# A change to a kernel

A Trainium2 kernel in Tile. Each change is traced through the code before it is run; then its result is given, and at the end why.

## The inputs

From the reference program:

~~~python
D_MODEL = 1024
BATCH = 1
SEQ = 1024
DEPTH = 1
RET_HEADS = 4
RET_HEAD_DIM = 128
RET_WIDTH = RET_HEADS * RET_HEAD_DIM
RET_CHUNK = 128
ROPE_BASE = 10000.0
SGU_GROUPS = 4
SGU_GROUP_DIM = 128
SGU_WIDTH = SGU_GROUPS * SGU_GROUP_DIM
SGU_CHUNK = 128
MIX_WIDTH = RET_WIDTH + SGU_WIDTH
PROJ_WIDTH = 4 * RET_WIDTH + 2 * SGU_WIDTH
D_FF = 2816
CONV_WIDTH = 3
EPS = 1e-6
kernel_name = "hymba_style_retention_sgu_convffn"
_first_inputs = setup_inputs
_narrow_inputs = setup_inputs
_drawn_inputs = setup_inputs
def setup_inputs(seed: int = 0) -> dict:
    key = jax.random.key(seed)
    ks = jax.random.split(key, 16)
    f32 = jnp.float32
    nrm = lambda k, shape, scale: jax.random.normal(k, shape, f32) * scale
    return {
        "x": nrm(ks[0], (BATCH, SEQ, D_MODEL), 1.0),
        "mix_norm_g": 1.0 + nrm(ks[1], (DEPTH, D_MODEL), 0.01),
        "w_in": nrm(ks[2], (DEPTH, D_MODEL, PROJ_WIDTH), D_MODEL ** -0.5),
        "ret_norm_g": 1.0 + nrm(ks[3], (DEPTH, RET_WIDTH), 0.01),
        "sgu_ln_g": 1.0 + nrm(ks[4], (DEPTH, SGU_GROUPS, SGU_GROUP_DIM), 0.01),
        "sgu_ln_b": nrm(ks[5], (DEPTH, SGU_GROUPS, SGU_GROUP_DIM), 0.01),
        "sgu_w_s": nrm(ks[6], (DEPTH, SGU_GROUPS, SGU_CHUNK, SGU_CHUNK), SGU_CHUNK ** -0.5),
        "sgu_b_s": 1.0 + nrm(ks[7], (DEPTH, SGU_GROUPS, SGU_CHUNK), 0.01),
        "w_out": nrm(ks[8], (DEPTH, MIX_WIDTH, D_MODEL), MIX_WIDTH ** -0.5),
        "ffn_norm_g": 1.0 + nrm(ks[9], (DEPTH, D_MODEL), 0.01),
        "w_up": nrm(ks[10], (DEPTH, D_MODEL, 2 * D_FF), D_MODEL ** -0.5),
        "conv_w": nrm(ks[11], (DEPTH, CONV_WIDTH, 2 * D_FF), CONV_WIDTH ** -0.5),
        "conv_b": nrm(ks[12], (DEPTH, 2 * D_FF), 0.01),
        "w_down": nrm(ks[13], (DEPTH, D_FF, D_MODEL), D_FF ** -0.5),
        "final_norm_g": 1.0 + nrm(ks[14], (D_MODEL,), 0.01),
    }
def setup_inputs(seed=0):
    import zlib
    import numpy as np
    out = dict(_first_inputs(seed))
    spreads = {}
    factors = {'mix_norm_g': 5.241,
     'ret_norm_g': 8.0,
     'sgu_ln_g': 8.0,
     'sgu_ln_b': 8.0,
     'sgu_b_s': 8.0,
     'ffn_norm_g': 8.0,
     'conv_b': 8.0,
     'final_norm_g': 5.738}
    for name, (base, spread) in spreads.items():
        noise = np.random.default_rng([zlib.crc32(name.encode()), seed]).standard_normal(out[name].shape)
        drawn = base * np.exp(spread * noise) if base else spread * noise
        out[name] = __import__('jax').numpy.asarray(drawn.astype(out[name].dtype))
    for name, factor in factors.items():
        out[name] = (out[name] * factor).astype(out[name].dtype)
    return out
def setup_inputs(seed=0):
    out = dict(_narrow_inputs(seed))
    wider = {'ret_norm_g': 8.2,
     'sgu_ln_g': 11.4,
     'sgu_ln_b': 10.43,
     'sgu_b_s': 8.06,
     'ffn_norm_g': 5.55,
     'conv_b': 5.52,
     'final_norm_g': 6.42}
    for name, times in wider.items():
        mean = out[name].mean()
        out[name] = (mean + times * (out[name] - mean)).astype(out[name].dtype)
    return out
def setup_inputs(seed=0):
    import zlib
    import numpy as np
    out = dict(_drawn_inputs(seed))
    spreads = {}
    factors = {}
    for name, (base, spread) in spreads.items():
        noise = np.random.default_rng([zlib.crc32(name.encode()), seed]).standard_normal(out[name].shape)
        drawn = base * np.exp(spread * noise) if base else spread * noise
        out[name] = __import__('jax').numpy.asarray(drawn.astype(out[name].dtype))
    for name, factor in factors.items():
        out[name] = (out[name] * factor).astype(out[name].dtype)
    return out
~~~

## The kernel

This version passes the check below. Lines that stand in the diff are not repeated here, as marked.

~~~python
import math
from contextlib import ExitStack
import numpy as np
import concourse.bass as bass
import concourse.tile as tile
from concourse import mybir
from concourse._compat import with_exitstack
F32 = mybir.dt.float32
F32R = mybir.dt.float32r
AF = mybir.ActivationFunctionType
ALU = mybir.AluOpType
P = 128
D = 1024
S = 1024
KT = D // P
NCH = S // P
NH = 4
NG = 4
FF = 2816
FT = FF // P
# ... lines 21 to 27 stand in the diff
    inv = np.power(10000.0, -np.arange(half) / half).astype(f)
    ang = (np.arange(S, dtype=f)[:, None] * inv[None, :]).astype(f)
    cos, sin = np.cos(ang).astype(f), np.sin(ang).astype(f)
    cosT = np.concatenate([cos.T, cos.T], 0)
    sinT = np.concatenate([sin.T, -sin.T], 0)
    lg = np.log(f(1.0) - np.power(f(2.0), f(-5.0) - np.arange(NH, dtype=f))).astype(f)
    pos = np.arange(P, dtype=f)
    diff = pos[None, :] - pos[:, None]
    scale = f(P ** -0.5)
    dm = np.where(diff[None] >= 0, np.exp(lg[:, None, None] * np.maximum(diff, f(0))[None]), f(0)).astype(f)
    maskT = (dm * scale).transpose(1, 0, 2)
    kdec = (np.exp(lg[:, None] * (f(P) - f(1) - pos)[None]).astype(f) * scale).T
    qdec = np.exp(lg[:, None] * (pos + f(1))[None]).astype(f)
# ... lines 41 to 49 stand in the diff
        "cdec": [float(c) for c in cdec],
    }
HC = host_constants()
VEC = {"g1": (0, 8), "g2": (8, 8), "gf": (16, 8), "gr": (24, 4), "lng": (28, 4), "kdec": (32, 4), "cw": (36, 132), "cb": (168, 44)}
NVEC = 212
@with_exitstack
# ... lines 56 to 84 stand in the diff
        wl = wp.tile([P, 8, P], F32R, tag="wl", name=name + "l")
        nc.scalar.activation(wh[:, :n], src, AF.Copy)
# ... lines 87 to 103 stand in the diff
        n = len(r)
# ... lines 105 to 339 stand in the diff
                nc.scalar.activation(sq, y, AF.Square)
            else:
                t = H(f"xq{th}{n}")
                nc.scalar.activation(t, y, AF.Square)
# ... lines 344 to 422 stand in the diff
        nc.vector.tensor_tensor(a, a, b, ALU.mult)
# ... lines 424 to 437 stand in the diff
                    x2[n] = U(f"x2{n}")
# ... lines 439 to 464 stand in the diff
    a = {k: np.asarray(v) for k, v in inputs.items()}
    c = np.ascontiguousarray
    def cols(w, kt):
        j = w.shape[1] // P
        return c(w.reshape(kt, P, j, P).transpose(1, 2, 0, 3))
    def per_part(v):
        return v.reshape(-1, P).T
    x = a["x"][0]
    vec = np.concatenate([
        per_part(a["mix_norm_g"][0]), per_part(a["ffn_norm_g"][0]), per_part(a["final_norm_g"]),
        per_part(a["ret_norm_g"][0]), per_part(a["sgu_ln_g"][0]), HC["kdec"],
        per_part(a["conv_w"][0]), per_part(a["conv_b"][0])], axis=1)
    arrays = {
        "xT": c(x.T.reshape(KT, P, S).transpose(1, 0, 2)),
        "xN": c(x.reshape(NCH, P, D).transpose(1, 0, 2)),
        "w_in": cols(a["w_in"][0], KT),
        "w_out": cols(a["w_out"][0], KT),
        "w_up": cols(a["w_up"][0], KT),
        "w_down": cols(a["w_down"][0], FT),
        "vec": c(vec),
# ... lines 485 to 491 stand in the diff
    out = nc.dram_tensor("out_0", (P, KT, S), F32, kind="ExternalOutput").ap()
    with tile.TileContext(nc, schedule_with_timeline_sim=True) as tc:
        decoder_layer(tc, io, out)
    r = run_bass_kernel_spmd(nc, [{f"in_{k}": v for k, v in arrays.items()}], core_ids=[0])
    o = r.results[0]["out_0"]
    return c(o.transpose(2, 1, 0).reshape(1, S, D))
~~~

## The check

Each version is built for the chip and then run in the instruction-level simulator with its race detector on. The run must end, and the outputs must be finite and agree with the reference within bounds. A version can fail by a data race, a semaphore race, a deadlock, NaN or inf, wrong values, a read of memory that it has not written, or a refusal by the build. The simulator fills memory that was never written with NaN and refuses most reads of bytes that still belong to an earlier tile. Tile gives a tile its slot at its first write; tiles of one tag take their slots in the order in which the code first writes them, while other ready work may be reordered; a deadlock over slots is found when the kernel is built.

## Change 1, to the kernel above

~~~diff
--- before.py
+++ after.py
@@ -21,7 +21,7 @@
 HALF = 512
 EPS = 1e-6
 PAIR = (P, 2, HALF)
-CHUNKS = [(0, 6), (6, 12), (12, 17), (17, 22)]
+CHUNKS = [(0, 6), (6, 12), (12, 18), (18, 22)]
 def host_constants():
     f = np.float32
     half = P // 2
@@ -41,9 +41,8 @@
     cdec = np.exp(lg * f(P)).astype(f)
     tri = (pos[:, None] <= pos[None, :]).astype(f)
     return {
+        "mq": np.ascontiguousarray(np.stack([maskT, np.broadcast_to(qdec[None], (P, NH, P))], 2).astype(f)),
         "rope": np.ascontiguousarray(np.stack([cosT, sinT], 1).astype(f)),
-        "maskT": np.ascontiguousarray(maskT.astype(f)),
-        "qdec": np.ascontiguousarray(np.broadcast_to(qdec[None], (P, NH, P)).astype(f)),
         "kdec": np.ascontiguousarray(kdec.astype(f)),
         "tri": tri,
         "ident": np.eye(P, dtype=f),
@@ -56,29 +55,34 @@
 def decoder_layer(ctx, tc, io, out):
     nc = tc.nc
     cp = ctx.enter_context(tc.tile_pool(name="cp", bufs=1))
-    up = ctx.enter_context(tc.tile_pool(name="up", bufs=35))
-    hp = ctx.enter_context(tc.tile_pool(name="hp", bufs=5))
-    wp = ctx.enter_context(tc.tile_pool(name="wp", bufs=4))
+    up = ctx.enter_context(tc.tile_pool(name="up", bufs=38))
+    hp = ctx.enter_context(tc.tile_pool(name="hp", bufs=4))
+    wp = ctx.enter_context(tc.tile_pool(name="wp", bufs=3))
     sp = ctx.enter_context(tc.tile_pool(name="sp", bufs=2))
     pp = ctx.enter_context(tc.tile_pool(name="pp", bufs=4, space=bass.MemoryType.PSUM))
     dp = ctx.enter_context(tc.tile_pool(name="dp", bufs=1, space=bass.MemoryType.DRAM))
     def U(name, dt=F32, shape=(P, 1024)):
         return up.tile(list(shape), dt, tag="u", name=name)
-    def H(name, dt=F32, shape=(P, 512)):
-        return hp.tile(list(shape), dt, tag="h", name=name)
+    def H(name, shape=(P, 512)):
+        return hp.tile(list(shape), F32, tag="h", name=name)
     def A(name):
-        return pp.tile([P, HALF], F32, tag="acc", name=name)
+        return pp.tile([P, HALF], F32, tag="acc", name=name, bufs=5)
     def M(name, shape=(P, 512)):
-        return pp.tile(list(shape), F32, tag="sm", name=name)
+        return pp.tile(list(shape), F32, tag="sm", name=name, bufs=3)
+    def W(name):
+        return wp.tile([P, 8, P], F32, tag="w", name=name, bufs=4)
     vec = cp.tile([P, NVEC], F32, name="vec")
     ident = cp.tile([P, P], F32, name="ident")
     ones = cp.tile([P, P], F32, name="ones")
+    tri = cp.tile([P, P], F32, name="tri")
     epst = cp.tile([P, 1], F32, name="epst")
     mhalf = cp.tile([P, 8], F32, name="mhalf")
+    rc1 = cp.tile([P, 8], F32, name="rc1")
     def V(key, j=None):
         o, n = VEC[key]
         return vec[:, o:o + n] if j is None else vec[:, o + j:o + j + 1]
     hs = lambda t, h: t[:, h * HALF:(h + 1) * HALF]
+    cut = lambda n: slice(n * P, (n + 1) * P)
     def split_w(src, name):
         n = src.shape[1]
         wh = wp.tile([P, 8, P], F32R, tag="wh", name=name + "h")
@@ -87,17 +91,13 @@
         nc.vector.tensor_tensor(wl[:, :n], src, wh[:, :n].bitcast(F32), ALU.subtract)
         return wh, wl
     def load_w(src, name, n=KT):
-        w = wp.tile([P, 8, P], F32, tag="w", name=name, bufs=5)
+        w = W(name)
         nc.sync.dma_start(w[:, :n], src)
         return split_w(w[:, :n], name)
-    def split(src, name, g=None):
+    def split(src, name):
         h, l = U(name + "h", F32R, src.shape), U(name + "l", F32R, src.shape)
-        if g is None:
-            nc.scalar.activation(h, src, AF.Copy)
-            nc.vector.tensor_tensor(l, src, h.bitcast(F32), ALU.subtract)
-        else:
-            nc.scalar.activation(h, src, AF.Identity, scale=g)
-            nc.vector.scalar_tensor_tensor(l, src, g, h.bitcast(F32), ALU.mult, ALU.subtract)
+        nc.scalar.activation(h, src, AF.Copy)
+        nc.vector.tensor_tensor(l, src, h.bitcast(F32), ALU.subtract)
         return h, l
     def mm(ps, w, r):
         wh, wl = w
@@ -105,235 +105,298 @@
         for k in range(n):
             rh, rl = r[k]
             for t, (a, b) in enumerate(((wh, rh), (wh, rl), (wl, rh))):
-                nc.tensor.matmul(ps, a[:, k], b, start=(k == 0 and t == 0), stop=(k == n - 1 and t == 2))
-    def halves(r, half):
-        return [(hs(h, half), hs(l, half)) for h, l in r]
-    def pairs(r):
-        return [(h[:, m], l[:, m]) for h, l in r for m in range(2)]
-    def project(src, r, name, w=None):
-        if w is None:
-            w = load_w(src, name)
+                a = a[k] if isinstance(a, list) else a[:, k]
+                nc.tensor.matmul(ps, a, b, start=(k == 0 and t == 0), stop=(k == n - 1 and t == 2))
+    def product(ps, w, o, r, start):
+        wh, wl = w
+        for k in range(4):
+            rh, rl = r[k // 2]
+            for t, (a, b) in enumerate(((wh, rh), (wh, rl), (wl, rh))):
+                nc.tensor.matmul(ps, a[:, o + k], b[:, k % 2], start=(start and k == 0 and t == 0), stop=(k == 3 and t == 2), skip_group_check=not start)
+    def steps(ws, R, name, res):
+        wa, wb = ws
+        sub = lambda o, a, b, op=ALU.subtract: nc.vector.tensor_tensor(o, a, b, op)
+        La = split_w(wa, name + "a")
+        yield
+        X, Z = A(name + "X"), A(name + "Z")
+        ra, rb = U(name + "ra"), U(name + "rb")
+        res += [ra, rb]
+        p1 = H(name + "p1")
+        product(X, La, 0, R["R11"], True)
+        nc.scalar.activation(p1, X, AF.Copy)
+        product(Z, La, 4, R["R21"], True)
+        sub(hs(ra, 0), Z, p1, ALU.add)
+        yield
+        s12 = W(name + "s")
+        sub(s12[:, :4], wb[:, :4], wb[:, 4:], ALU.add)
+        sub(s12[:, 4:], s12[:, :4], wa[:, :4])
+        Ls = split_w(s12, name + "b")
+        yield
+        Y = A(name + "Y")
+        p5, u2 = H(name + "p5"), H(name + "u2")
+        product(Y, Ls, 0, R["T1"], True)
+        nc.scalar.activation(p5, Y, AF.Copy)
+        yield
+        product(X, Ls, 4, R["T2"], False)
+        nc.scalar.activation(u2, X, AF.Copy)
+        yield
+        s34 = W(name + "t")
+        sub(s34[:, 4:], wa[:, 4:], s12[:, 4:])
+        sub(s34[:, :4], wa[:, :4], wb[:, :4])
+        Lt = split_w(s34, name + "c")
+        yield
+        product(Y, Lt, 4, R["R22"], False)
+        sub(hs(ra, 1), Y, u2, ALU.add)
+        yield
+        product(X, Lt, 0, R["T3"], False)
+        sub(hs(rb, 1), X, p5, ALU.add)
+        yield
+        Lb = split_w(wb[:, 4:], name + "d")
+        yield
+        product(X, Lb, 0, R["T4"], False)
+        nc.scalar.activation(hs(rb, 0), X, AF.Copy)
+        yield
+    def load_pair(srcs, name, tile=W):
+        ws = [tile(f"{name}w{j}") for j in range(2)]
+        for w, src in zip(ws, srcs):
+            nc.sync.dma_start(w, src)
+        return ws
+    def unit(srcs, R, name):
         res = []
-        for half in range(2):
-            ps = A(f"{name}p{half}")
-            mm(ps, w, pairs(r[half]))
-            res.append(ps)
+        for _ in steps(load_pair(srcs, name), R, name, res):
+            pass
         return res
-    wv, wk = [wp.tile([P, 8, P], F32, tag="w", name=f"w{j}0", bufs=5) for j in range(2)]
+    def first_units(blocks, ws, names):
+        r11, r21, r12, r22 = blocks
+        R = {}
+        res = [[], []]
+        g = [steps(w, R, n, r) for w, n, r in zip(ws, names, res)]
+        def both():
+            for x in g:
+                next(x)
+        def block(key, parts):
+            R[key] = [split(p, f"{key}{j}") for j, p in enumerate(parts)]
+        def sub(eng, o, a, b):
+            for j in range(2):
+                eng.tensor_tensor(o[j], a[j], b[j], ALU.subtract)
+        block("R11", r11)
+        both()
+        block("R21", r21)
+        both()
+        sub(nc.vector, r11, r12, r11)
+        block("T1", r11)
+        sub(nc.gpsimd, r12, r22, r12)
+        both()
+        both()
+        sub(nc.vector, r11, r22, r11)
+        block("T2", r11)
+        both()
+        block("R22", r22)
+        both()
+        both()
+        sub(nc.gpsimd, r21, r21, r11)
+        block("T3", r12)
+        both()
+        block("T4", r21)
+        both()
+        both()
+        return R, res
+    ws0 = [[W("wk0"), W("wq0")], [U("wv0", F32, (P, 8, P)), U("wg0", F32, (P, 8, P))]]
     raw = [[U(f"x{half}{j}", F32, PAIR) for j in range(4)] for half in range(2)]
     xn = [U(f"xn{n}") for n in range(NCH)]
     rope = [U("cosR"), U("sinR")]
-    mq = U("mq", F32, (P, 2, NH, P))
-    with tc.manual_schedule(engines={mybir.EngineType.SP}):
-        nc.sync.dma_start(vec, io["vec"])
-        nc.sync.dma_start(wv, io["w_in"][:, 8])
-        for half in range(2):
-            for j in range(4):
-                nc.sync.dma_start(raw[half][j], io["xT"][:, 2 * j:2 * j + 2, half * HALF:(half + 1) * HALF])
-            if half == 0:
-                nc.sync.dma_start(wk, io["w_in"][:, 4])
-        for n in range(NCH):
-            nc.sync.dma_start(xn[n], io["xN"][:, n])
-        nc.sync.dma_start(ident, io["ident"])
-        for j in range(2):
-            nc.sync.dma_start(rope[j], io["rope"][:, j])
-        nc.sync.dma_start(mq[:, 0], io["maskT"])
-        nc.sync.dma_start(mq[:, 1], io["qdec"])
-    with tc.manual_schedule(engines={mybir.EngineType.Activation, mybir.EngineType.DVE}):
-        first = [split_w(wv, "wv0")]
-        x = [[], []]
-        for half in range(2):
-            for j in range(4):
-                r = raw[half][j]
-                h, l = U(f"x{half}{j}h", F32R, PAIR), U(f"x{half}{j}l", F32R, PAIR)
-                for m in range(2):
-                    g = V("g1", 2 * j + m)
-                    nc.scalar.activation(h[:, m], r[:, m], AF.Identity, scale=g)
-                    nc.vector.scalar_tensor_tensor(l[:, m], r[:, m], g, h[:, m].bitcast(F32), ALU.mult, ALU.subtract)
-                x[half].append((h, l))
-            if half == 0:
-                first.append(split_w(wk, "wk0"))
     nc.vector.memset(ones, 1.0)
     nc.vector.memset(epst, EPS)
     nc.vector.memset(mhalf, -0.5)
-    def rstd_columns(ss, name):
+    with tc.manual_schedule(engines={mybir.EngineType.SP}):
+        def ldx(half, j):
+            nc.sync.dma_start(raw[half][j], io["xT"][:, 2 * j:2 * j + 2, half * HALF:(half + 1) * HALF])
+        def ldw(u, m, j):
+            nc.sync.dma_start(ws0[u][m], io["w_in"][:, j])
+        nc.sync.dma_start(vec, io["vec"])
+        ldx(0, 0)
+        ldw(0, 0, 4)
+        ldx(0, 1)
+        ldx(0, 2)
+        ldx(0, 3)
+        ldw(1, 0, 8)
+        ldx(1, 0)
+        ldx(1, 1)
+        ldw(0, 1, 0)
+        ldx(1, 2)
+        ldx(1, 3)
+        ldw(1, 1, 12)
+        nc.sync.dma_start(ident, io["ident"])
+        for n in range(NCH):
+            nc.sync.dma_start(xn[n], io["xN"][:, n])
+        for j in range(2):
+            nc.sync.dma_start(rope[j], io["rope"][:, j])
+        nc.sync.dma_start(tri, io["tri"])
+    for half in range(2):
+        for j in range(4):
+            for m in range(2):
+                r = raw[half][j][:, m]
+                if half == 0:
+                    nc.vector.tensor_scalar(r, r, V("g1", 2 * j + m), None, ALU.mult)
+                else:
+                    nc.scalar.activation(r, r, AF.Identity, scale=V("g1", 2 * j + m))
+    R, early = first_units([raw[0][:2], raw[0][2:], raw[1][:2], raw[1][2:]], ws0, ["A0", "B0"])
+    def rstd_columns(ss, width, name):
+        n = ss.shape[1]
         ms = sp.tile([P, 8], F32, tag="ms", name=name + "ms")
-        nc.vector.tensor_scalar(ms, ss, 1.0 / D, EPS, ALU.mult, ALU.add)
+        nc.vector.tensor_scalar(ms[:, :n], ss, 1.0 / width, EPS, ALU.mult, ALU.add)
         rc = sp.tile([P, 8], F32, tag="rc", name=name + "rc")
-        nc.gpsimd.tensor_tensor(rc, ms, mhalf, ALU.pow)
+        nc.gpsimd.tensor_tensor(rc[:, :n], ms[:, :n], mhalf[:, :n], ALU.pow)
         return rc
-    def spread(rc, dst, name):
-        dg = U(name + "dg", F32, (P, 8, P))
-        nc.vector.tensor_tensor(dg, ident.unsqueeze(1).to_broadcast([P, 8, P]), rc.unsqueeze(2).to_broadcast([P, 8, P]), ALU.mult)
-        for half in range(2):
-            ps = M(f"{name}bc{half}")
-            nc.tensor.matmul(ps, ones, dg[:, half * 4:(half + 1) * 4], start=True, stop=True)
-            nc.scalar.activation(hs(dst, half), ps, AF.Copy)
     ss1 = sp.tile([P, 8], F32, tag="ss", name="ss1")
     for n in range(NCH):
         nc.scalar.activation(xn[n], xn[n], AF.Square, accum_out=ss1[:, n:n + 1])
-    rc1 = cp.tile([P, 8], F32, name="rc1")
-    nc.vector.tensor_copy(rc1, rstd_columns(ss1, "r1"))
+    nc.vector.tensor_copy(rc1, rstd_columns(ss1, D, "r1"))
     rb1 = U("rb1")
-    spread(rc1, rb1, "r1")
+    dg = U("dg", F32, (P, 8, P))
+    nc.vector.tensor_tensor(dg, ident.unsqueeze(1).to_broadcast([P, 8, P]), rc1.unsqueeze(2).to_broadcast([P, 8, P]), ALU.mult)
+    for half in range(2):
+        ps = M(f"r1bc{half}")
+        nc.tensor.matmul(ps, ones, dg[:, half * 4:(half + 1) * 4], start=True, stop=True)
+        nc.scalar.activation(hs(rb1, half), ps, AF.Copy)
     for j in range(2):
         nc.vector.tensor_tensor(rope[j], rope[j], rb1, ALU.mult)
     mixd = dp.tile([P, 8, S], F32, name="mixd")
+    chunks = lambda t: t.rearrange("p (n c) -> p n c", c=P)
+    def rotate(t, name):
+        b = U(name + "b")
+        nc.vector.tensor_tensor(b[0:64], t[64:128], rope[1][64:128], ALU.mult)
+        nc.vector.tensor_tensor(b[64:128], t[0:64], rope[1][0:64], ALU.mult)
+        nc.vector.tensor_tensor(t, t, rope[0], ALU.mult)
+        nc.gpsimd.tensor_tensor(t, t, b, ALU.add)
+    def small4(name, f, n=4):
+        ps = M(name, (P, 4, P))
+        for j in range(n):
+            f(ps[:, j], j)
+        return ps
+    def mixed(half):
+        cols = slice(half * HALF, (half + 1) * HALF)
+        rows = [(0, 2), (4, 6), (2, 4), (6, 7)]
+        ld = [U(f"mr{half}{a}", F32, (P, b - a, HALF)) for a, b in rows]
+        for t, (a, b) in zip(ld, rows):
+            nc.sync.dma_start(t, mixd[:, a:b, cols])
+        res = []
+        for t, (a, b) in zip(ld, rows):
+            hi, lo = split(t, f"mx{half}{a}")
+            res += [(hi[:, m], lo[:, m]) for m in range(b - a)]
+        return res
+    MIX = [0, 1, 4, 5, 2, 3, 6, 7]
     for h in range(NH):
-        def rot(ps, name):
-            t = U(name)
-            for half in range(2):
-                a, b = H(f"{name}a{half}"), H(f"{name}b{half}")
-                nc.vector.tensor_tensor(a, ps[half], hs(rope[0], half), ALU.mult)
-                nc.vector.tensor_tensor(b[0:64], ps[half][64:128], hs(rope[1], half)[64:128], ALU.mult)
-                nc.vector.tensor_tensor(b[64:128], ps[half][0:64], hs(rope[1], half)[0:64], ALU.mult)
-                nc.gpsimd.tensor_tensor(hs(t, half), a, b, ALU.add)
-            return t
-        vT = U(f"vT{h}")
-        pv = project(io["w_in"][:, 8 + h], x, f"wv{h}", first[0] if h == 0 else None)
-        for half in range(2):
-            nc.scalar.activation(hs(vT, half), pv[half], AF.Copy)
-        kT = rot(project(io["w_in"][:, 4 + h], x, f"wk{h}", first[1] if h == 0 else None), f"kT{h}")
-        qT = rot(project(io["w_in"][:, h], x, f"wq{h}"), f"qT{h}")
-        v = U(f"v{h}", F32, (P, 8, P))
+        hc = sp.tile([P, 4, P], F32, tag="hc", name=f"hc{h}")
+        nc.sync.dma_start(hc[:, 0:2], io["mq"][:, h])
+        kT, qT = early[0] if h == 0 else unit([io["w_in"][:, 4 + h], io["w_in"][:, h]], R, f"A{h}")
+        rotate(kT, f"k{h}")
+        rotate(qT, f"q{h}")
         kn = U(f"kn{h}", F32, (P, 8, P))
         for half in range(2):
-            pk, pt = M(f"pk{h}{half}", (P, 4, P)), M(f"pvt{h}{half}", (P, 4, P))
-            for j in range(4):
-                n = half * 4 + j
-                nc.tensor.transpose(pk[:, j], kT[:, n * P:(n + 1) * P], ident)
-                nc.tensor.transpose(pt[:, j], vT[:, n * P:(n + 1) * P], ident)
+            pk = small4(f"pk{h}{half}", lambda o, j: nc.tensor.transpose(o, kT[:, cut(half * 4 + j)], ident))
             nc.scalar.activation(kn[:, half * 4:half * 4 + 4], pk, AF.Identity, scale=V("kdec", h))
-            nc.vector.tensor_tensor(v[:, half * 4:half * 4 + 4], pt, rc1[:, half * 4:half * 4 + 4].unsqueeze(2).to_broadcast([P, 4, P]), ALU.mult)
-        qd = U(f"qd{h}", F32, (P, 8, P))
-        nc.gpsimd.tensor_tensor(qd, qT.rearrange("p (n t) -> p n t", t=P), mq[:, 1, h].unsqueeze(1).to_broadcast([P, 8, P]), ALU.mult)
         sT = U(f"sT{h}", F32, (P, 8, P))
         for half in range(2):
-            pS = M(f"pS{h}{half}", (P, 4, P))
+            ps = small4(f"pS{h}{half}", lambda o, j: nc.tensor.matmul(o, kT[:, cut(half * 4 + j)], qT[:, cut(half * 4 + j)], start=True, stop=True))
+            nc.vector.tensor_tensor(sT[:, half * 4:half * 4 + 4], ps, hc[:, 0].unsqueeze(1).to_broadcast([P, 4, P]), ALU.mult)
+        qd = chunks(qT)
+        nc.gpsimd.tensor_tensor(qd, qd, hc[:, 1].unsqueeze(1).to_broadcast([P, 8, P]), ALU.mult)
+        vT, sg = early[1] if h == 0 else unit([io["w_in"][:, 8 + h], io["w_in"][:, 12 + h]], R, f"B{h}")
+        v = chunks(vT)
+        pv = [small4(f"pv{h}{half}", lambda o, j: nc.tensor.transpose(o, vT[:, cut(half * 4 + j)], ident)) for half in range(2)]
+        for half in range(2):
+            nc.vector.tensor_tensor(v[:, half * 4:half * 4 + 4], pv[half], rc1[:, half * 4:half * 4 + 4].unsqueeze(2).to_broadcast([P, 4, P]), ALU.mult)
+        nc.vector.tensor_tensor(sg, sg, rb1, ALU.mult)
+        nc.scalar.activation(sg, sg, AF.Silu)
+        pkv = [small4(f"pkv{h}{half}", lambda o, j: nc.tensor.matmul(o, kn[:, half * 4 + j], v[:, half * 4 + j], start=True, stop=True), 4 - half) for half in range(2)]
+        st = kn
+        for n in range(NCH - 1):
+            src = pkv[n // 4][:, n % 4]
+            if n == 0:
+                nc.vector.tensor_copy(st[:, 0], src)
+            else:
+                nc.vector.scalar_tensor_tensor(st[:, n], st[:, n - 1], HC["cdec"][h], src, ALU.mult, ALU.add)
+        ss = sp.tile([P, 8], F32, tag="ss", name=f"oss{h}")
+        of = U(f"of{h}", F32, (P, 8, P))
+        for half in range(2):
+            lo = half * 4
+            def attend(o, j):
+                n = lo + j
+                nc.tensor.matmul(o, sT[:, n], v[:, n], start=True, stop=(n == 0))
+                if n:
+                    nc.tensor.matmul(o, qd[:, n], st[:, n - 1], start=False, stop=True)
+            po = small4(f"po{h}{half}", attend)
+            on = of[:, lo:lo + 4]
             for j in range(4):
-                n = half * 4 + j
-                nc.tensor.matmul(pS[:, j], kT[:, n * P:(n + 1) * P], qT[:, n * P:(n + 1) * P], start=True, stop=True)
-            nc.vector.tensor_tensor(sT[:, half * 4:half * 4 + 4], pS, mq[:, 0, h].unsqueeze(1).to_broadcast([P, 4, P]), ALU.mult)
-        st = U(f"st{h}", F32, (P, 8, P))
-        for half in range(2):
-            lo, hi = half * 4, min(half * 4 + 4, NCH - 1)
-            pkv = M(f"pkv{h}{half}", (P, 4, P))
-            for n in range(lo, hi):
-                nc.tensor.matmul(pkv[:, n - lo], kn[:, n], v[:, n], start=True, stop=True)
-            for n in range(lo, hi):
-                if n == 0:
-                    nc.vector.tensor_copy(st[:, 1], pkv[:, 0])
-                else:
-                    nc.vector.scalar_tensor_tensor(st[:, n + 1], st[:, n], HC["cdec"][h], pkv[:, n - lo], ALU.mult, ALU.add)
-        pg = project(io["w_in"][:, 12 + h], x, f"wg{h}")
-        sg = U(f"sg{h}")
-        for half in range(2):
-            nc.vector.tensor_tensor(hs(sg, half), pg[half], hs(rb1, half), ALU.mult)
-        nc.scalar.activation(sg, sg, AF.Silu)
-        om = U(f"om{h}")
-        for half in range(2):
-            po = M(f"po{h}{half}", (P, 4, P))
-            for j in range(4):
-                n = half * 4 + j
-                nc.tensor.matmul(po[:, j], v[:, n], sT[:, n], start=True, stop=(n == 0))
-                if n:
-                    nc.tensor.matmul(po[:, j], st[:, n], qd[:, n], start=False, stop=True)
-            pof = po.rearrange("p a b -> p (a b)")
-            o = H(f"o{h}{half}")
-            nc.scalar.activation(o, pof, AF.Copy)
-            sq = H(f"osq{h}{half}")
-            nc.scalar.activation(sq, o, AF.Square)
-            pm = M(f"pm{h}{half}")
-            nc.tensor.matmul(pm, ones, sq, start=True, stop=True)
-            rs = H(f"ors{h}{half}")
-            nc.scalar.activation(rs, pm, AF.Sqrt, scale=1.0 / P, bias=epst)
-            nc.vector.reciprocal(rs, rs)
-            nc.gpsimd.tensor_tensor(o, o, rs, ALU.mult)
-            nc.vector.scalar_tensor_tensor(hs(om, half), o, V("gr", h), hs(sg, half), ALU.mult, ALU.mult)
-        nc.sync.dma_start(mixd[:, h], om)
-    ws = U("ws", F32, (P, 2, NG, P))
-    nc.sync.dma_start(ws[:, 0], io["wsT"])
-    tri = cp.tile([P, P], F32, name="tri")
-    nc.sync.dma_start(tri, io["tri"])
-    nc.vector.tensor_tensor(ws[:, 0], ws[:, 0], tri.unsqueeze(1).to_broadcast([P, NG, P]), ALU.mult)
-    lb = U("lb", F32, (P, 2, NG, P))
-    nc.sync.dma_start(lb[:, 0], io["lnb"].partition_broadcast(P))
-    nc.sync.dma_start(lb[:, 1], io["bs"].partition_broadcast(P))
-    pc = M("pc", (P, NG, P))
-    for g in range(NG):
-        nc.tensor.matmul(pc[:, g], lb[:, 0, g], ws[:, 0, g], start=True, stop=True)
-    nc.vector.tensor_tensor(lb[:, 1], pc, lb[:, 1], ALU.add)
-    for g in range(NG):
-        psv = project(io["w_in"][:, 20 + g], x, f"ws{g}")
-        svT = U(f"svT{g}")
-        for half in range(2):
-            nc.scalar.activation(hs(svT, half), psv[half], AF.Copy)
-        sv = U(f"sv{g}", F32, (P, 8, P))
+                nc.scalar.activation(on[:, j], po[:, j], AF.Square, accum_out=ss[:, lo + j:lo + j + 1])
+            rc = rstd_columns(ss[:, lo:lo + 4], P, f"o{h}{half}")
+            nc.vector.tensor_tensor(on, po, rc[:, :4].unsqueeze(2).to_broadcast([P, 4, P]), ALU.mult)
+            pt = small4(f"pt{h}{half}", lambda o, j: nc.tensor.transpose(o, on[:, j], ident))
+            nc.vector.scalar_tensor_tensor(hs(sg, half), pt.rearrange("p a b -> p (a b)"), V("gr", h), hs(sg, half), ALU.mult, ALU.mult)
+        nc.sync.dma_start(mixd[:, h], sg)
+        g = h
+        ws, cb = hc[:, 2], hc[:, 3]
+        nc.sync.dma_start(ws, io["wsT"][:, g])
+        nc.vector.tensor_tensor(ws, ws, tri, ALU.mult)
+        lb = sp.tile([P, P], F32, tag="lb", name=f"lb{g}", bufs=1)
+        nc.sync.dma_start(lb, io["lnb"][g].partition_broadcast(P))
+        nc.sync.dma_start(cb, io["bs"][g].partition_broadcast(P))
+        pc = M(f"pc{g}", (P, P))
+        nc.tensor.matmul(pc, lb, ws, start=True, stop=True)
+        nc.vector.tensor_tensor(cb, pc, cb, ALU.add)
+        svT, u = unit([io["w_in"][:, 20 + g], io["w_in"][:, 16 + g]], R, f"G{g}")
+        if g == NG - 1:
+            mx = [mixed(0), None]
+        nc.vector.tensor_tensor(u, u, rb1, ALU.mult)
+        nc.scalar.activation(u, u, AF.Gelu)
+        sv = chunks(svT)
+        pt = [small4(f"psv{g}{half}", lambda o, j: nc.tensor.transpose(o, svT[:, cut(half * 4 + j)], ident)) for half in range(2)]
         bst = sp.tile([P, 8, 6], F32, tag="bst", name=f"bst{g}")
         mv = sp.tile([P, 8, 2], F32, tag="mv", name=f"mv{g}")
-        for half in range(2):
-            pt = M(f"psvt{g}{half}", (P, 4, P))
-            for j in range(4):
-                n = half * 4 + j
-                nc.tensor.transpose(pt[:, j], svT[:, n * P:(n + 1) * P], ident)
-            for j in range(4):
-                n = half * 4 + j
-                nc.scalar.activation(sv[:, n], pt[:, j], AF.Gelu, scale=rc1[:, n:n + 1])
+        for n in range(NCH):
+            nc.scalar.activation(sv[:, n], pt[n // 4][:, n % 4], AF.Gelu, scale=rc1[:, n:n + 1])
         for n in range(NCH):
             nc.vector.bn_stats(bst[:, n], sv[:, n])
             nc.vector.bn_aggr(mv[:, n], bst[:, n])
-        ve = sp.tile([P, 8], F32, tag="ve", name=f"ve{g}")
-        nc.vector.tensor_scalar(ve, mv[:, :, 1], EPS, None, ALU.add)
-        rv = sp.tile([P, 8], F32, tag="rv", name=f"rv{g}")
-        nc.gpsimd.tensor_tensor(rv, ve, mhalf, ALU.pow)
+        rv = rstd_columns(mv[:, :, 1], 1.0, f"v{g}")
         for n in range(NCH):
             nc.vector.tensor_scalar(sv[:, n], sv[:, n], mv[:, n, 0:1], rv[:, n:n + 1], ALU.subtract, ALU.mult)
-        m = U(f"m{g}", F32, (P, 8, P))
+        mf = U(f"m{g}", F32, (P, 8, P))
         for half in range(2):
-            pm = M(f"pmx{g}{half}", (P, 4, P))
-            for j in range(4):
-                nc.tensor.matmul(pm[:, j], sv[:, half * 4 + j], ws[:, 0, g], start=True, stop=True)
-            nc.vector.scalar_tensor_tensor(m[:, half * 4:half * 4 + 4], pm, V("lng", g), lb[:, 1, g].unsqueeze(1).to_broadcast([P, 4, P]), ALU.mult, ALU.add)
-        pu = project(io["w_in"][:, 16 + g], x, f"wu{g}")
-        u = U(f"u{g}")
-        for half in range(2):
-            nc.vector.tensor_tensor(hs(u, half), pu[half], hs(rb1, half), ALU.mult)
-        nc.scalar.activation(u, u, AF.Gelu)
-        mf = m.rearrange("p a b -> p (a b)")
-        nc.gpsimd.tensor_tensor(mf, mf, u, ALU.mult)
-        nc.sync.dma_start(mixd[:, 4 + g], mf)
-    mx = [[], []]
-    for half in range(2):
-        mr = [U(f"mr{half}{j}", F32, PAIR) for j in range(4)]
-        for j in range(4):
-            nc.sync.dma_start(mr[j], mixd[:, 2 * j:2 * j + 2, half * HALF:(half + 1) * HALF])
-        for j in range(4):
-            mx[half].append(split(mr[j], f"mx{half}{j}"))
+            m = mf[:, half * 4:half * 4 + 4]
+            pm = small4(f"pmx{g}{half}", lambda o, j: nc.tensor.matmul(o, sv[:, half * 4 + j], ws, start=True, stop=True))
+            nc.vector.scalar_tensor_tensor(m, pm, V("lng", g), cb.unsqueeze(1).to_broadcast([P, 4, P]), ALU.mult, ALU.add)
+            nc.gpsimd.tensor_tensor(hs(u, half), m.rearrange("p a b -> p (a b)"), hs(u, half), ALU.mult)
+        if g < NG - 1:
+            nc.sync.dma_start(mixd[:, 4 + g], u)
     def rstd_rows(sq, name):
-        pm = A(name + "pm")
-        nc.tensor.matmul(pm, ones, sq, start=True, stop=True)
+        n = sq.shape[1]
+        pm = M(name + "pm")
+        nc.tensor.matmul(pm[:, :n], ones, sq, start=True, stop=True)
         rs = H(name)
-        nc.scalar.activation(rs, pm, AF.Sqrt, scale=1.0 / D, bias=epst)
-        nc.vector.reciprocal(rs, rs)
+        nc.scalar.activation(rs[:, :n], pm[:, :n], AF.Sqrt, scale=1.0 / D, bias=epst)
+        nc.vector.reciprocal(rs[:, :n], rs[:, :n])
         return rs
     x2d = dp.tile([P, 8, S], F32, name="x2d")
-    R = {}
-    nrm = [None, None]
-    def split2(parts, name):
-        hl = [split(p, f"{name}{j}") for j, p in enumerate(parts)]
-        R[name] = hl
+    nrm = []
+    m7 = split(u, "mx7")
+    mx[1] = mixed(1)
+    for half in range(2):
+        mx[half].append(tuple(hs(t, half) for t in m7))
     for th in range(2):
         cols = slice(th * HALF, (th + 1) * HALF)
         sq = H(f"sq{th}")
         xr = []
         for n in range(8):
-            w = load_w(io["w_out"][:, n], f"wo{th}{n}")
+            wh, wl = load_w(io["w_out"][:, n], f"wo{th}{n}")
+            w = [[t[:, k] for k in MIX] for t in (wh, wl)]
             if n % 2 == 0:
                 t = U(f"xr{th}{n}", F32, PAIR)
                 nc.sync.dma_start(t, io["xT"][:, n:n + 2, cols])
                 xr.append(t)
             ps = A(f"po{th}{n}")
-            mm(ps, w, pairs(mx[th]))
+            mm(ps, w, mx[th])
             y = xr[-1][:, n % 2]
             nc.vector.tensor_tensor(y, ps, y, ALU.add)
             if n == 0:
@@ -344,79 +407,30 @@
                 nc.vector.tensor_tensor(sq, sq, t, ALU.add)
             if n % 2:
                 nc.sync.dma_start(x2d[:, n - 1:n + 1, cols], xr[-1])
-        rs = rstd_rows(sq, f"r2{th}")
-        nx = []
+        nx = [U(f"nx{th}{j}", F32, PAIR) for j in range(4)]
+        for n in range(8):
+            nc.scalar.activation(nx[n // 2][:, n % 2], xr[n // 2][:, n % 2], AF.Identity, scale=V("g2", n))
+        rs = rstd_rows(sq, f"r2{th}").unsqueeze(1).to_broadcast(list(PAIR))
         for j in range(4):
-            t = U(f"nx{th}{j}", F32, PAIR)
-            for m in range(2):
-                nc.vector.scalar_tensor_tensor(t[:, m], xr[j][:, m], V("g2", 2 * j + m), rs, ALU.mult, ALU.mult)
-            nx.append(t)
-        nrm[th] = nx
-        if th == 0:
-            split2(nx[:2], "R11")
-            split2(nx[2:], "R21")
-    def comb(a, b, name):
-        res = []
-        for j in range(2):
-            t = U(f"{name}{j}", F32, PAIR)
-            nc.vector.tensor_tensor(t, a[j], b[j], ALU.subtract)
-            res.append(t)
-        return res
-    r11, r21, r12, r22 = nrm[0][:2], nrm[0][2:], nrm[1][:2], nrm[1][2:]
-    t1 = comb(r12, r11, "T1")
-    split2(t1, "T1")
-    t2 = comb(r22, t1, "T2")
-    split2(t2, "T2")
-    t3 = comb(r22, r12, "T3")
-    split2(t3, "T3")
-    split2(r22, "R22")
-    t4 = comb(r21, t2, "T4")
-    split2(t4, "T4")
+            (nc.gpsimd if th and j > 1 else nc.vector).tensor_tensor(nx[j], nx[j], rs, ALU.mult)
+        nrm += [nx[:2], nx[2:]]
     gd = dp.tile([P, FT, S], F32, name="gd")
-    def product(ps, w, o, r, start, stop):
-        wh, wl = w
-        for k in range(4):
-            rh, rl = R[r][k // 2]
-            for t, (a, b) in enumerate(((wh, rh), (wh, rl), (wl, rh))):
-                nc.tensor.matmul(ps, a[:, o + k], b[:, k % 2], start=(start and k == 0 and t == 0), stop=(k == 3 and t == 2), skip_group_check=not start)
     def taps(r, i):
         t = U(f"cv{i}")
         nc.scalar.activation(t, r, AF.Identity, scale=V("cw", 88 + i), bias=V("cb", i))
         nc.vector.scalar_tensor_tensor(t[:, 1:], r[:, :S - 1], V("cw", 44 + i), t[:, 1:], ALU.mult, ALU.add)
         nc.vector.scalar_tensor_tensor(t[:, 2:], r[:, :S - 2], V("cw", i), t[:, 2:], ALU.mult, ALU.add)
         return t
+    R, early = first_units(nrm, [load_pair([io["w_up"][:, i], io["w_up"][:, FT + i]], f"u{i}", (W, lambda n: U(n, F32, (P, 8, P)))[i]) for i in range(2)], ["u0", "u1"])
+    def gates(lo, hi):
+        gr = [U(f"gr{i}") for i in range(lo, hi)]
+        for i in range(lo, hi):
+            nc.sync.dma_start(gr[i - lo], gd[:, i])
+        return [split(gr[i - lo], f"g{i}") for i in range(lo, hi)]
     for i in range(FT):
-        wa = wp.tile([P, 8, P], F32, tag="w", name=f"ua{i}", bufs=5)
-        nc.sync.dma_start(wa, io["w_up"][:, i])
-        wb = wp.tile([P, 8, P], F32, tag="w", name=f"ub{i}", bufs=5)
-        nc.sync.dma_start(wb, io["w_up"][:, FT + i])
-        s12 = wp.tile([P, 8, P], F32, tag="w", name=f"us{i}", bufs=5)
-        s34 = wp.tile([P, 8, P], F32, tag="w", name=f"ut{i}", bufs=5)
-        L1 = split_w(wa, f"la{i}")
-        nc.vector.tensor_tensor(s12[:, :4], wb[:, :4], wb[:, 4:], ALU.add)
-        nc.vector.tensor_tensor(s12[:, 4:], s12[:, :4], wa[:, :4], ALU.subtract)
-        L12 = split_w(s12, f"lb{i}")
-        nc.vector.tensor_tensor(s34[:, :4], wa[:, :4], wb[:, :4], ALU.subtract)
-        nc.vector.tensor_tensor(s34[:, 4:], wa[:, 4:], s12[:, 4:], ALU.subtract)
-        L34 = split_w(s34, f"lc{i}")
-        L2 = split_w(wb[:, 4:], f"ld{i}")
-        X, Dp, E = A(f"X{i}"), A(f"D{i}"), M(f"E{i}")
-        ra, rb = U(f"ra{i}"), U(f"rb{i}")
-        p1, p5, u2 = H(f"p1{i}"), H(f"p5{i}"), H(f"u2{i}")
-        product(X, L1, 0, "R11", True, False)
-        nc.scalar.activation(p1, X, AF.Copy)
-        product(Dp, L12, 0, "T1", True, False)
-        nc.scalar.activation(p5, Dp, AF.Copy)
-        product(X, L12, 4, "T2", False, False)
-        nc.scalar.activation(u2, X, AF.Copy)
-        product(E, L1, 4, "R21", True, True)
-        nc.vector.tensor_tensor(hs(ra, 0), E, p1, ALU.add)
-        product(X, L34, 0, "T3", False, False)
-        nc.vector.tensor_tensor(hs(rb, 1), X, p5, ALU.add)
-        product(Dp, L34, 4, "R22", False, True)
-        nc.vector.tensor_tensor(hs(ra, 1), Dp, u2, ALU.add)
-        product(X, L2, 0, "T4", False, True)
-        nc.scalar.activation(hs(rb, 0), X, AF.Copy)
+        ra, rb = early[i] if i < 2 else unit([io["w_up"][:, i], io["w_up"][:, FT + i]], R, f"u{i}")
+        if i == FT - 1:
+            gs0 = gates(*CHUNKS[0])
         a = taps(ra, i)
         nc.scalar.activation(a, a, AF.Silu)
         b = taps(rb, FT + i)
@@ -424,14 +438,9 @@
         nc.sync.dma_start(gd[:, i], a)
     x2 = [None] * 8
     for c, (lo, hi) in enumerate(CHUNKS):
-        gs = []
-        for i in range(lo, hi):
-            gr = U(f"gr{i}")
-            nc.sync.dma_start(gr, gd[:, i])
-            gs.append(split(gr, f"g{i}"))
-        last = c == len(CHUNKS) - 1
         nk = hi - lo
-        if not last:
+        gs = gates(lo, hi) if c else gs0
+        if c < len(CHUNKS) - 1:
             for n in range(8):
                 w = load_w(io["w_down"][:, n, lo:hi], f"wd{c}{n}", nk)
                 if c == 0:
@@ -439,26 +448,41 @@
                     nc.sync.dma_start(x2[n], x2d[:, n])
                 for half in range(2):
                     ps = A(f"pd{c}{n}{half}")
-                    mm(ps, w, halves(gs, half))
+                    mm(ps, w, [(hs(a, half), hs(b, half)) for a, b in gs])
                     nc.vector.tensor_tensor(hs(x2[n], half), ps, hs(x2[n], half), ALU.add)
-        else:
-            for half in range(2):
-                sq3 = H(f"sq3{half}")
-                for n in range(8):
-                    w = load_w(io["w_down"][:, n, lo:hi], f"wd{c}{n}{half}", nk)
-                    ps = A(f"pd{c}{n}{half}")
-                    mm(ps, w, halves(gs, half))
-                    nc.vector.tensor_tensor(hs(x2[n], half), ps, hs(x2[n], half), ALU.add)
-                    if n == 0:
-                        nc.scalar.activation(sq3, hs(x2[n], half), AF.Square)
-                    else:
-                        t = H(f"x3q{n}{half}")
-                        nc.scalar.activation(t, hs(x2[n], half), AF.Square)
-                        nc.gpsimd.tensor_tensor(sq3, sq3, t, ALU.add)
-                rs = rstd_rows(sq3, f"r3{half}")
-                for n in range(8):
-                    nc.vector.scalar_tensor_tensor(hs(x2[n], half), hs(x2[n], half), V("gf", n), rs, ALU.mult, ALU.mult)
-                    nc.sync.dma_start(hs(out[:, n], half), hs(x2[n], half))
+            continue
+        ws = [None] * 8
+        for b0, nb in ((0, 512), (512, 256), (768, 256)):
+            blk = slice(b0, b0 + nb)
+            q = 1024 // nb
+            sq = H(f"sq3{b0}")[:, :nb]
+            ys = []
+            for n in range(8):
+                if b0 == 0:
+                    w = W(f"wd{c}{n}")
+                    nc.sync.dma_start(w[:, :nk], io["w_down"][:, n, lo:hi])
+                    wr = U(f"wdr{n}", F32R, (P, 2, nk, P))
+                    wh, wl = wr[:, 0], wr[:, 1]
+                    nc.scalar.activation(wh, w[:, :nk], AF.Copy)
+                    nc.vector.tensor_tensor(wl, w[:, :nk], wh.bitcast(F32), ALU.subtract)
+                    ws[n] = (wh, wl)
+                ps = A(f"pd{c}{n}{b0}")
+                mm(ps[:, :nb], ws[n], [(a[:, blk], b[:, blk]) for a, b in gs])
+                if n % q == 0:
+                    ys.append(U(f"y{b0}{n}", F32, (P, q, nb)))
+                y = ys[-1][:, n % q]
+                nc.vector.tensor_tensor(y, ps[:, :nb], x2[n][:, blk], ALU.add)
+                t = H(f"x3q{b0}{n}")[:, :nb]
+                if n == 0:
+                    nc.scalar.activation(sq, y, AF.Square)
+                else:
+                    nc.scalar.activation(t, y, AF.Square)
+                    nc.vector.tensor_tensor(sq, sq, t, ALU.add)
+                nc.scalar.activation(y, y, AF.Identity, scale=V("gf", n))
+            rs = rstd_rows(sq, f"r3{b0}")[:, :nb]
+            for i, y in enumerate(ys):
+                nc.vector.tensor_tensor(y, y, rs.unsqueeze(1).to_broadcast([P, q, nb]), ALU.mult)
+                nc.sync.dma_start(out[:, i * q:(i + 1) * q, blk], y)
 def kernel(**inputs):
     import concourse.bacc as bacc
     from concourse.bass_utils import run_bass_kernel_spmd
@@ -485,7 +509,7 @@
         "wsT": c(a["sgu_w_s"][0].transpose(2, 0, 1)),
         "lnb": c(a["sgu_ln_b"][0]),
         "bs": c(a["sgu_b_s"][0]),
-        **{k: HC[k] for k in ("rope", "maskT", "qdec", "tri", "ident")},
+        **{k: HC[k] for k in ("rope", "mq", "tri", "ident")},
     }
     nc = bacc.Bacc("TRN2", target_bir_lowering=False, num_devices=1)
     io = {k: nc.dram_tensor(f"in_{k}", v.shape, F32, kind="ExternalInput").ap() for k, v in arrays.items()}
~~~

### Trace

1. Hunks in order.
 - `CHUNKS`: third chunk is now 12 to 18, last 18 to 22.
 - Host constants: `maskT` and `qdec` become one array `mq` of shape (P, NH, 2, P).
 - Pools: `up` 35 to 38, `hp` 5 to 4, `wp` 4 to 3 (tags `wh`, `wl`), tag `w` 5 to 4, `acc` 5 banks, `sm` 3 banks. `tri` and `rc1` move to the top of `cp`.
 - `mm` takes lists; `product` has `start` only.
 - New generator `steps`, with `unit` (one pair of weight blocks) and `first_units` (two generators in lockstep).
 - Input loads are reordered; g1 is applied in place.
 - Retention and gating heads are fused in one loop, with tile `hc` and in-place `v`, `qd`, `st`.
 - The mix, norm, FFN and tail sections are rewritten; the last chunk uses column blocks 512, 256, 256.
 - `kernel` passes `mq`.

2. SBUF sum, per partition.
 - `up`: 38 × 4096 = 155648. `hp`: 4 × 2048 = 8192. `wh` and `wl`: 6 × 4096 = 24576. `w`: 4 × 4096 = 16384. Together 204800.
 - `cp`: 848 + 3 × 512 + 4 + 32 + 32 = 2452, or 2496 with each rounded up to 32 bytes.
 - `sp`: `ms`, `rc`, `ss` 192; `hc` 2 × 2048 = 4096; `lb` 512; `bst` 384; `mv` 128. Together 5312.
 - The total is 212608. The Trainium skill's SBUF page gives about 208 KiB usable on trn2, which is 212992. It fits, with only a few hundred bytes over.
 - `wdr` at nk = 4 is 2 × 4 × 128 × 4 = 4096 bytes, exactly a `u` slot; that is why the last chunk has to be 4 long.

3. PSUM: `acc` 5 plus `sm` 3 is 8 banks, all of them. It fits.

4. Is the block arithmetic still right? With A11 = `wa[:, :4]`, A12 = `wa[:, 4:]`, A21 and A22 from `wb`: `s12` holds S1 = A21 + A22 and S2 = S1 − A11; `s34` holds S3 = A11 − A21 and S4 = A12 − S2.
 - X runs P1, then + S2·T2, then + S3·T3, then + A22·T4, with T4 = R21 − T2, so `rb` half 0 is right in sign.
 - Y runs S1·T1 then + S4·R22; adding `u2` gives `ra` half 1.
 - `first_units` makes T1 = r12 − r11 into `r11`, r22 − r12 into `r12`, T2 = r22 − T1 into `r11`, then r21 − T2 into `r21`. The values hold.

5. Do the lockstep calls match the generator's yields? The yields are: 1 La, 2 X and Z, 3 s12, 4 Y, 5 X with T2, 6 s34, 7 Y with R22, 8 X with T3, 9 Lb, 10 X with T4. The `both()` calls number 1 after R11, 1 after R21, 2 after T1, 1 after T2, 2 after R22, 1 after T3, 2 after T4: ten. Each key is in `R` before its use, and the tenth call ends on the last `yield`.

6. Banks in lockstep: first writes are X0, Z0, X1, Z1, Y0, Y1, six tiles for 5 slots. Z0 is last read by `sub(hs(ra, 0), Z, p1, ALU.add)` in call 2, before Y1's first write in call 4. No block there.

7. Tag `h` in lockstep: order p1 of A, p1 of B, p5 of A, p5 of B, u2 of A, u2 of B. The two p1 tiles end in call 2, so the u2 tiles get their slots. This one is also free.

8. Tag `wh`, 3 slots: La of A, La of B, Ls of A, Ls of B. La of A is last read by the products of call 2; Ls of B comes in call 3. Then Lt of A in call 6 takes what La of B left. Fine as far as this tag goes.

9. Tag `w`, 4 slots, in the first `first_units`. The weights are `ws0 = [[W("wk0"), W("wq0")], [U("wv0", ...), U("wg0", ...)]]`, so unit A takes 2 `w` slots and unit B takes none.
 - Calls 1 and 2 write no new `w` tile. Live: wk0, wq0.
 - Call 3 runs `s12 = W(name + "s")` in each generator. First writes: A0s, then B0s. Live: wk0, wq0, A0s, B0s. All four slots are taken.
 - Calls 4 and 5 write only `acc` and `h` tiles. None of the four is released in them.
 - Call 6, generator A: `s34 = W(name + "t")`, first written by `sub(s34[:, 4:], wa[:, 4:], s12[:, 4:])`. A0t needs a fifth slot.

10. Could one of the four be released before that write?
 - wk0 (`wa`) is read by this very instruction and by the next, `sub(s34[:, :4], wa[:, :4], wb[:, :4])`.
 - wq0 (`wb`) is read by the next one and again in call 9 by `split_w(wb[:, 4:], name + "d")`.
 - A0s is read by this very instruction.
 - B0s is read in call 6 by generator B's `sub(s34[:, 4:], wa[:, 4:], s12[:, 4:])`, which first writes B0t, a later tile of the same tag.
 So every holder has its last reader at or behind the blocked write. Reordering other ready work does not help: B0t cannot be first written before A0t, and would need a slot too. The wait is a cycle: A0t waits for a slot, and each slot waits for A0t's write or for one behind it.

11. Does some line give a fifth slot? `W` says `tag="w", ... bufs=4`, and `load_w` and `load_pair` use the same `W`. The removed lines had `bufs=5`. No line closes the suspicion. The FFN's `first_units` call has the same layout, pair 0 in `W` and pair 1 in `U`, and would block the same way. A single `unit` needs wa, wb, s12, s34: four, which fits; only the lockstep pair exceeds it.

12. Other places, briefly. In `rotate`, `t` is overwritten after both `b` products read it, a dependence that Tile orders. `st = kn` is written after both `pkv` halves read `kn`; chunk 7 of `kn` is simply unused. GpSimd's new operands (among them `qd`, `hs(u, half)`, `nx`) all lie in SBUF. `MIX` matches the row order [(0,2), (4,6), (2,4), (6,7)] plus the block 7 split. None of these fails ahead of step 10.

13. Weighing: the slot cycle on tag `w` is certain on every schedule and lies in the first projection pair, so it is met while the kernel is built, before any value exists. The space sum is tight but fits. The forecast is a deadlock over slots.

Verdict before the run: it deadlocks (chance of passing: 4 in 100).

### Result

The version deadlocked.

~~~text
DeadlockException: Deadlock detected!
Tile lb1_1172 (needed by I-1173, InstDMACopy from kernel.py::343) is waiting for a slot of tag 'lb' of pool 'sp' (bufs=1); all of that tag's slots are held by lb0_604.
Tile hc2_1369 (needed by I-1370, InstDMACopy from kernel.py::291) is waiting for a slot of tag 'hc' of pool 'sp' (bufs=2); all of that tag's slots are held by hc0_483, hc1_801.
Tile A0t_339 (needed by I-340, InstTensorTensor from kernel.py::118) is waiting for a slot of tag 'w' of pool 'wp' (bufs=4); all of that tag's slots are held by A0s_249, B0s_256, wk0_82, wq0_83.
If the tiles on a line above must be live at the same time, raise bufs= for their tag or give some of them another tag.
  line 517, in kernel: with tile.TileContext(nc, schedule_with_timeline_sim=True) as tc:
~~~

## Trying a fix

Steps 9 and 10 found this fault: the message's third line has `A0t` waiting on tag `w`, held by `A0s`, `B0s`, `wk0` and `wq0`. After `La`, `wa` serves only `s12` and `s34`, so S3 and S4 can overwrite it, in both `first_units` calls.

~~~diff
--- before.py
+++ after.py
@@ -141,8 +141,7 @@
         nc.scalar.activation(u2, X, AF.Copy)
         yield
-        s34 = W(name + "t")
-        sub(s34[:, 4:], wa[:, 4:], s12[:, 4:])
-        sub(s34[:, :4], wa[:, :4], wb[:, :4])
-        Lt = split_w(s34, name + "c")
+        sub(wa[:, 4:], wa[:, 4:], s12[:, 4:])
+        sub(wa[:, :4], wa[:, :4], wb[:, :4])
+        Lt = split_w(wa, name + "c")
         yield
         product(Y, Lt, 4, R["R22"], False)
~~~

Lockstep now needs four `w` slots and a single `unit` three, with no added space. `La` and `s12` read `wa` before it is overwritten, and Tile orders that. The waits of `lb1` and `hc2` look like consequences of the stalled first units. The remaining risk is a hidden fault in tag `u`, whose 38 slots carry 28 split tiles: the T4 splits need about 36, provided the `xn` tiles are squared and released early. Chance of passing: 80 in 100.

The patched version passed the check.

The run confirms that four `w` slots suffice and that tag `u` fits; the patched version was not run on a chip. The patch cures the fault for the check. The edit in `steps` also serves the FFN's `first_units` call. It gives up a separate `s34` tile: `wa` keeps its slot through the `Lt` split, and the overwrite waits for the reads by `La` and `s12`. The forecast's 36 was not measured.

## Why change 1 failed

A tile waits for a slot of its tag until an earlier holder's last reader is done; where every such reader stands at or behind the waiting write and cannot be reordered ahead of it, the wait is a cycle. The rule comes from the check's slot order, the message and the code. Before the change, each FFN block wrote four `w` tiles against `bufs=5`, and no second block was interleaved with it by the code.

On a chip. The build stops while the instructions are being ordered, so no program exists and nothing reaches a chip.

The trace in hindsight. The forecast was right; steps 9 and 10 decided it. Step 12 did not examine tags `lb` and `hc`, which the message also lists; the patched version passed with both unchanged, so those waits followed from the blocked units. That pass also settles the tight space sum of step 2 for the builder. The failing version's build never showed the second cycle, in the FFN, that step 11 predicted; the patched version passed with the same cure there.

To carry over. When two instances of a routine are interleaved, count for each tag the tiles live at every step across both instances, and compare with `bufs`, rather than counting one instance alone.
